# A change to a kernel

A Trainium2 kernel in Tile. Each change is traced through the code before it is run; then its result is given, and at the end why.

## The inputs

From the reference program:

~~~python
D_MODEL = 1024
BATCH = 1
SEQ = 256
DEPTH = 1
GRID_W = 64
CTX_LEN = 256
EPS = 1e-6
S5_WIDTH = D_MODEL
S5_GROUP = 16
S5_GROUPS = S5_WIDTH // S5_GROUP
S5_STATE = 64
S5_DT_MIN = 1e-3
S5_DT_MAX = 1e-1
SSD_WIDTH = 2 * D_MODEL
SSD_HEADDIM = 64
SSD_HEADS = SSD_WIDTH // SSD_HEADDIM
SSD_GROUPS = 8
SSD_HPG = SSD_HEADS // SSD_GROUPS
SSD_STATE = 128
SSD_CONV = 5
SSD_CHUNK = 128
SSD_CONV_DIM = SSD_WIDTH + 2 * SSD_GROUPS * SSD_STATE
SSD_DT_MIN = 1e-3
SSD_DT_MAX = 1e-1
IN_STATE_COLS = S5_WIDTH + SSD_CONV_DIM + 2 * SSD_HEADS
IN_COLS = IN_STATE_COLS + SSD_WIDTH + 2 * D_MODEL
IN_SPLITS = (S5_WIDTH, S5_WIDTH + SSD_CONV_DIM, IN_STATE_COLS, IN_STATE_COLS + SSD_WIDTH, IN_STATE_COLS + SSD_WIDTH + D_MODEL)
N_EXPERTS = 32
TOP_K = 4
D_EXPERT = D_MODEL
SWIGLU_ALPHA = 1.702
SWIGLU_LIMIT = 7.0
MOE_BLOCK = 128
kernel_name = 'hybrid_s5_ssd_moe_dit_block'
~~~

The reference program's inputs, by name, type and shape:

~~~text
x: float32 [1, 256, 1024]
c: float32 [1, 1024]
ctx: float32 [1, 256, 1024]
c_ctx: float32 [1024]
ada_w: float32 [1, 1024, 6144]
ada_b: float32 [1, 6144]
norm_mix_w: float32 [1, 1024]
w_in: float32 [1, 1024, 9280]
s5_lam_re: float32 [1, 2, 64, 64]
s5_lam_im: float32 [1, 2, 64, 64]
s5_log_dt: float32 [1, 2, 64]
s5_b_re: float32 [1, 2, 64, 64, 16]
s5_b_im: float32 [1, 2, 64, 64, 16]
s5_c_re: float32 [1, 2, 64, 16, 64]
s5_c_im: float32 [1, 2, 64, 16, 64]
s5_d: float32 [1, 1024]
s5_glu_w: float32 [1, 1024, 1024]
s5_glu_b: float32 [1, 1024]
ssd_conv_w: float32 [1, 5, 4096]
ssd_conv_b: float32 [1, 4096]
ssd_dt_bias: float32 [1, 2, 32]
ssd_a_log: float32 [1, 2, 32]
ssd_d: float32 [1, 32]
ssd_norm_w: float32 [1, 2048]
w_branch_a: float32 [1, 1024, 1024]
w_branch_b: float32 [1, 2048, 1024]
w_out: float32 [1, 1024, 1024]
norm_ffn_w: float32 [1, 1024]
router_w: float32 [1, 1024, 32]
router_b: float32 [1, 32]
moe_w_gate: float32 [1, 32, 1024, 1024]
moe_b_gate: float32 [1, 32, 1024]
moe_w_up: float32 [1, 32, 1024, 1024]
moe_b_up: float32 [1, 32, 1024]
moe_w_down: float32 [1, 32, 1024, 1024]
moe_b_down: float32 [1, 32, 1024]
final_norm_w: float32 [1024]
~~~

## The kernel

This version passes the check below. Parts that the changes do not touch are left out, as marked.

~~~python
import math
from contextlib import ExitStack
import concourse.bass as bass
import concourse.tile as tile
from concourse import mybir
from concourse.masks import make_identity
F32 = mybir.dt.float32
F32R = mybir.dt.float32r
BF16 = mybir.dt.bfloat16
I32 = mybir.dt.int32
U32 = mybir.dt.uint32
AF = mybir.ActivationFunctionType
ALU = mybir.AluOpType
ET = mybir.EngineType
PSUM = bass.MemoryType.PSUM
DRAM = bass.MemoryType.DRAM
P = 128
D = 1024
KD = D // P
NTOK = 256
EPS = 1e-6
NE = 32
NG = 8
CAP = 64
NBW = 11, 6
NW, NH, NL = 4, 3, 3
LOOK = 2
S5POS = 0, 1, 3, 5
PRIO = dict(gemm=-1, conv=-1, out=0, decay=0, vgen=0, states=0, wgen=0, tables=0, other=-1)
PACE = dict(out=1, decay=1, vgen=1, states=1, wgen=1, tables=1)
NEAR = 100
def bcast(ap, axis, n):
    a = ap.unsqueeze(axis)
    shape = list(a.shape)
    shape[axis] = n
    return a.to_broadcast(shape)
def build(tc, I, out, dbg=None, upto=99):
    nc = tc.nc
    dve, act, pe, pool, sp = nc.vector, nc.scalar, nc.tensor, nc.gpsimd, nc.sync
    dbg = dbg or (lambda name, ap: None)
    lo_late = dve
    es = ExitStack()
    const = es.enter_context(tc.tile_pool(name="const", bufs=1))
    dram = es.enter_context(tc.tile_pool(name="dram", bufs=1, space=DRAM))
    ident = const.tile([P, P], F32, name="ident")
    make_identity(nc, ident)
    ones = const.tile([P, P], F32, name="ones")
    pool.memset(ones, 1.0)
    def tri(name, base, cm, step, t=None):
        t = const.tile([P, P], F32, name=name) if t is None else t
        pool.affine_select(out=t, in_=ones, compare_op=ALU.is_ge, fill=0.0, base=base,
                           pattern=[[step, P]], channel_multiplier=cm)
        return t
    triUL = const.tile([P, 2, P], F32, name="triUL")
    triU = tri("triU", 0, -1, 1, triUL[:, 0])
    triL = tri("triL", 0, 1, -1, triUL[:, 1])
    triUs = tri("triUs", -1, -1, 1)
    triLs = tri("triLs", -1, 1, -1)
    epsc = const.tile([P, 1], F32, name="epsc")
    dve.memset(epsc, EPS)
    halfpi = const.tile([P, 1], F32, name="halfpi")
    dve.memset(halfpi, math.pi / 2)
    md = dram.tile([2, 4, 512], F32, name="md")
    def modrow(dst, v):
        act.dma_start(dst, md.rearrange("h j n -> (h j) n")[2 * v:2 * v + 2].rearrange("a n -> (a n)").partition_broadcast(P))
    late = ExitStack()
    L = late.enter_context(tc.tile_pool(name="late", bufs=1))
    W = late.enter_context(tc.tile_pool(name="wstream", bufs=NW))
    H = late.enter_context(tc.tile_pool(name="whi", bufs=NH))
    ps = late.enter_context(tc.tile_pool(name="ps", bufs=1, space=PSUM))
    front = ExitStack()
    F = front.enter_context(tc.tile_pool(name="front", bufs=1, side="right"))
    def mm_ps(name="mm"):
        return ps.tile([P, 512], F32, tag="mm", name=name, bufs=2)
    def aux_ps(name="aux"):
        return ps.tile([P, 512], F32, tag="aux", name=name, bufs=2)
    def s5_ps(name="s5"):
        return ps.tile([P, 512], F32, tag="s5", name=name, bufs=2)
    def y_ps(name="yps"):
        return ps.tile([P, 512], F32, tag=name, name=name, bufs=1)
    cc = F.tile([P, 2, KD], F32, name="cc")
    sp.dma_start(cc, I["ccol"])
    xall = [F.tile([P, D], F32, tag=("R", "et", "rt", "et")[t], name="xall", bufs=1 + t % 2) for t in range(4)]
    for t in range(4):
        act.dma_start(xall[t], (I["xp"], I["ctx"])[t // 2][t % 2 * P:t % 2 * P + P, :])
    s5p = F.tile([P, 3, 64], F32, tag="cv3", name="s5p", bufs=2)
    sp.dma_start(s5p, I["s5p"])
    def param(shape, src, name):
        t = F.tile(shape, F32, name=name)
        pool.dma_start(t, src)
        return t
    adab1 = param([P, 16], I["adab1"], "adab1")
    nmw = param([P, KD], I["nmw"], "nmw")
    wdt = F.tile([P, KD, 64], F32, tag="cv0", name="wdt", bufs=2)
    pool.dma_start(wdt, I["wdt"])
    arow = F.tile([P, 64], F32, tag="cv1", name="arow", bufs=2)
    pool.dma_start(arow, I["alog"].partition_broadcast(P))
    dtb = F.tile([P, 64], F32, tag="cv2", name="dtb", bufs=2)
    pool.dma_start(dtb, I["dtb"].partition_broadcast(P))
    cw = param([P, 32, 5], I["cw"], "cw")
    cbias = param([P, 32], I["cb"], "cbias")
    ssdd = param([P, 16], I["ssdd"], "ssdd")
    ssdn = param([P, 16], I["ssdn"], "ssdn")
    d4 = param([P, 16], I["s5d"], "d4")
    glub = param([P, 8], I["glub"], "glub")
    s5b = L.tile([P, 2, 64, 16], F32, tag="l8a", name="s5b")
    pool.dma_start(s5b, I["s5b"])
    sil = F.tile([P, 2, KD], F32, name="sil")
    act.activation(sil, cc, AF.Silu)
    scl = F.tile([P, KD, 32], F32, name="scl")
    dve.tensor_copy(scl[:, :, 0:16], bcast(sil[:, 0, :], 2, 16))
    dve.tensor_copy(scl[:, :, 16:32], bcast(sil[:, 1, :], 2, 16))
    ss = F.tile([P, 4], F32, name="ss")
    for t in range(4):
        junk = F.tile([P, D], F32, tag="xw1", name="junk")
        act.activation(junk, xall[t], AF.Square, accum_out=ss[:, t:t + 1])
    rstd = F.tile([P, 4], F32, name="rstd")
    act.activation(rstd, ss, AF.Sqrt, scale=1.0 / D, bias=epsc)
    dve.reciprocal(rstd, rstd)
    for t in range(4):
        dve.tensor_scalar(xall[t], xall[t], rstd[:, t:t + 1], None, op0=ALU.mult)
    xT = L.tile([P, KD, 512], F32, tag="ybT", name="xT")
    for k in range(KD):
        pt = (mm_ps, lambda: y_ps("y5"), mm_ps, lambda: y_ps("yps"))[k % 4]()
        for t in range(4):
            pe.transpose(pt[:, t * P:(t + 1) * P], xall[t][:, k * P:(k + 1) * P], ident)
        act.copy(xT[:, k], pt)
    s5 = {}
    def s5_discretise():
        lr, li, ld = s5p[:, 0, :], s5p[:, 1, :], s5p[:, 2, :]
        n = [0]
        both = F.tile([P, 32, 64], F32, tag="Y", name="s5small")
        E, small = both[:, 0:18].rearrange("p (a k) g -> p a k g", a=2), both[:, 18:32]
        def t():
            n[0] += 1
            return small[:, n[0] - 1, :]
# ... lines 137 to 144 left out
        act.activation(ex, x, AF.Exp)
        act.activation(th, x, AF.Tanh, scale=0.5)
        r8 = F.tile([P, 64], F32, name="r8")
        act.activation(r8, x, AF.Exp, scale=8.0)
        MAGIC = 12582912.0
        k = t()
# ... lines 151 to 159 left out
        ab = t()
        act.activation(sn, y, AF.Sin, scale=0.5)
        act.activation(ab, y, AF.Abs, scale=0.5)
        act.activation(cs, ab, AF.Sin, scale=-1.0, bias=halfpi)
        em = ex
        mask = F.tile([P, 64], I32, tag="rot", name="s5mask", bufs=2)
# ... lines 166 to 192 left out
        fri = F.tile([P, 2, 64], F32, tag="adab", name="s5f")
# ... lines 194 to 204 left out
        tw = F.tile([P, 4, 64], F32, tag="dg", name="s5tw")
        def cmul(o0, o1, a0, a1, b, nb):
            w = tw[:, :nb, :]
            ar, ai = E[:, 0, a0:a1, :], E[:, 1, a0:a1, :]
            br, bi = bcast(E[:, 0, b, :], 1, nb), bcast(E[:, 1, b, :], 1, nb)
            dve.tensor_mul(w, ai, bi)
            dve.tensor_mul(E[:, 0, o0:o1, :], ar, br)
            dve.tensor_sub(E[:, 0, o0:o1, :], E[:, 0, o0:o1, :], w)
            dve.tensor_mul(w, ai, br)
            dve.tensor_mul(E[:, 1, o0:o1, :], ar, bi)
            dve.tensor_add(E[:, 1, o0:o1, :], E[:, 1, o0:o1, :], w)
# ... lines 216 to 218 left out
        EP = L.tile([P, 2, 9, 64], F32, name="EP")
        pool.tensor_copy(EP[0:64], E[0:64])
        pool.tensor_copy(EP[64:128], E[64:128, :, ::-1, :])
        root = F.tile([P, 2, 64], F32, name="root")
# ... lines 223 to 244 left out
    s5["Bb"] = F.tile([P, 2, 66, 16], F32, name="Bb")
    pool.memset(s5["Bb"][:, :, 64:66, :], 0.0)
    def matvec(pe, dst, wt, c, k):
        for j in range(4):
            pe.matmul(dst[32 * j:32 * j + 32, c * P:(c + 1) * P], scl[:, k], wt[:, j * P:(j + 1) * P], start=(k == 0), stop=(k == KD - 1))
    def ada_tile(n):
        n %= NW + NH + NL
        if n < NW:
            return W.tile([P, 512], F32, tag="w", name="ada")
        return H.tile([P, 512], F32, tag="hl"[n >= NW + NH], name="ada", bufs=NH if n < NW + NH else NL)
    uh = [L.tile([P, 4, 512], F32R, tag=f"uh{i}", name=f"uh{i}") for i in range(2)]
    ul = [L.tile([P, 4, 512], F32R, tag=f"ul{i}", name=f"ul{i}") for i in range(2)]
    modc = F.tile([P, 2, 2, KD], F32, name="modc")
    sc1 = F.tile([P, 2, KD], F32, name="sc1")
    m1, m1t = aux_ps(), aux_ps()
    for c in range(4):
# ... lines 261 to 264 left out
        r1 = F.tile([P, P], F32, tag="us", name="r1")
# ... lines 266 to 271 left out
        for k in (2 * c, 2 * c + 1):
            h_, l_ = uh[k // 4][:, k % 4], ul[k // 4][:, k % 4]
            for wh in range(2):
                o = slice(wh * 256, wh * 256 + 256)
                a, b = sc1[:, wh, k:k + 1], modc[:, wh, 0, k:k + 1]
                act.activation(h_[:, o], xT[:, k, o], AF.Identity, scale=a, bias=b)
                dve.tensor_scalar(xT[:, k, o], xT[:, k, o], a, b, op0=ALU.mult, op1=ALU.add)
            dve.tensor_tensor(l_, xT[:, k], h_.bitcast(F32), op=ALU.subtract)
    def mm3(out, a, b, first, last):
        pe.matmul(out, a[0], b[0], start=first, stop=False)
        pe.matmul(out, a[0], b[1], start=False, stop=False)
        pe.matmul(out, a[1], b[0], start=False, stop=last)
    def split(src, lo):
        w = W.tile([P, 512], F32, tag="w", name="w")
        sp.dma_start(w, src)
        hi = H.tile([P, 512], F32R, tag="h", name="hi")
        act.copy(hi, w)
        low = H.tile([P, 512], F32R, tag="l", name="low", bufs=NL)
        lo.tensor_tensor(low, w, hi.bitcast(F32), op=ALU.subtract)
        return hi, low
    U_dram = [dram.tile([P, 8, 64], F32, name=f"U{ct}") for ct in range(8)]
    def column(src, x, n, lo):
        pt = mm_ps()
        nk = src.shape[1]
        for k in range(nk):
            kk = k % 4
            if kk == 0:
                w = split(src[:, k:k + 4].rearrange("p k c -> p (k c)"), lo)
            mm3(pt[:, 0:n], [a[:, kk * P:(kk + 1) * P] for a in w], x(k), k == 0, k == nk - 1)
        return pt
    def ux(n):
        return lambda k: (uh[k // 4][:, k % 4, 0:n], ul[k // 4][:, k % 4, 0:n])
    id16 = F.tile([P, 16], F32, name="id16")
# ... lines 305 to 307 left out
    def ssd_dt():
        act.activation(arow, arow, AF.Exp)
        wdh = H.tile([P, KD, 64], F32R, tag="h", name="wdh")
        act.copy(wdh, wdt)
        wdl = H.tile([P, KD, 64], F32R, tag="l", name="wdl", bufs=NL)
# ... lines 313 to 316 left out
        dtr = F.tile([64, 512], F32, tag="Ut", name="dtr")
# ... lines 318 to 322 left out
        dtt = F.tile([P, 4, 4, 64], F32, tag="et", name="dtt", bufs=2)
        dtt = [dtt[:, i] for i in range(4)] + [F.tile([P, 4, 64], F32, tag="xtok", name="dtq")]
        def tt():
            n[0] += 1
            return dtt[n[0]]
        x, e, s_, s2, q = tt(), tt(), tt(), tt(), tt()
        dve.tensor_tensor(x, pt[:, 0:256].rearrange("p (t c) -> p t c", t=4), bcast(dtb, 1, 4), op=ALU.add)
        act.activation(e, x, AF.Abs)
        act.activation(e, e, AF.Exp, scale=-1.0)
        dve.tensor_scalar(s_, e, 2.0, None, op0=ALU.add)
        dve.reciprocal(s_, s_)
# ... lines 334 to 340 left out
        dt = F.tile([P, 4, 64], F32, tag="dg", name="dt")
        dve.scalar_tensor_tensor(dt, q, 2.0, x, op0=ALU.mult, op1=ALU.add)
        dtA = F.tile([P, 4, 64], F32, tag="Cn", name="dtA")
# ... lines 344 to 351 left out
        arows = F.tile([64, 256], F32, tag="us", name="arows")
        act.copy(arows, pr[0:64, 0:256])
        acd = dram.tile([64, 256], F32, name="acd")
        act.dma_start(acd, arows)
        lnd = F.tile([P, 2, 64], F32, name="lnd")
        act.activation(lnd, dt[:, 0:2], AF.Ln)
        acs = F.tile([P, 2, 64], F32, name="acs")
# ... lines 359 to 370 left out
        wend = F.tile([P, 8, 32], F32, name="wend")
# ... lines 372 to 375 left out
    ybT = L.tile([P, 16, 256], F32, tag="ybT", name="ybT")
    gate = {}
    def mixers():
        plan = Plan(nc)
        pe, dve, act, pool, sp = plan.pe, plan.dve, plan.act, plan.pool, plan.sp
        tile_, mark, slot = plan.tile, plan.mark, plan.slot
# ... lines 382 to 384 left out
        def add(kind, src, n, *who):
            cols.append((kind, src, n, who))
# ... lines 387 to 398 left out
        def gemm():
            blocks = [(i, k) for i, c in enumerate(cols) for k in range(0, KD, 4)]
            seq, raw, cut = blocks, {}, {}
            def load(b):
                raw[b] = tile_(W, [P, 512], F32, "w", NW)
                i, k = b
                sp.dma_start(raw[b], cols[i][1][:, k:k + 4].rearrange("p k c -> p (k c)"))
            def parts_of(b):
                w = raw.pop(b)
                yield "act", w, slot("h", NH)
                hi = tile_(H, [P, 512], F32R, "h", NH)
                act.copy(hi, w)
                lo = dve if plan.clock["dve"] + 600 < plan.clock["pool"] + 1200 else pool
                yield lo.name, hi, slot("l", NL)
                low = tile_(H, [P, 512], F32R, "l", NL)
                lo.tensor_tensor(low, w, hi.bitcast(F32), op=ALU.subtract)
                cut[b] = hi, low
# ... lines 416 to 420 left out
            for n, b in enumerate(seq):
# ... lines 422 to 430 left out
                yield "pe", cut[b][0], cut[b][1]
                w = cut.pop(b)
                for kk in range(4):
                    a = [x[:, kk * P:(kk + 1) * P] for x in w]
# ... lines 435 to 444 left out
        def take(*who):
            i = where[who]
            return i, acc[i], ("col", i)
# ... lines 448 to 477 left out
        def sigmoids():
            for v in range(2):
                n = 4 - 2 * v
                tags = [(F, "et")] * 2 if v == 0 else [(L, "xl")] * 2 + [(L, "mb")] * 2
                for m in range(8):
                    yield "act", ("col", where["gate", v, m]), ("out", NG - 1), AF.Sigmoid
                    if m % n == 0:
                        t_ = tile_(tags[m // n][0], [P, n, 256], F32, tags[m // n][1], 2)
                    i, pt, _ = take("gate", v, m)
                    gate[v, m] = t_[:, m % n]
                    act.activation(gate[v, m], pt[:, 0:256], AF.Sigmoid)
                    mark(("free", i))
# ... lines 490 to 502 left out
        def outer(dst, a, b, negate, name):
            shape = list(dst.shape[2:])
            t1 = tile_(F, [P] + shape, F32, name, 1)
            ee, cc_ = [bcast(x, 3, shape[2]) for x in a], [bcast(x, 2, shape[1]) for x in b]
            dve.tensor_mul(t1, ee[1], cc_[1])
            yield "dve",
            dve.tensor_mul(dst[:, 0], ee[0], cc_[0])
            yield "dve",
            dve.tensor_sub(dst[:, 0], dst[:, 0], t1)
            yield "dve",
            t2 = tile_(F, [P] + shape, F32, name, 1)
            dve.tensor_mul(t2, ee[1], cc_[0])
            yield "dve",
            dve.tensor_mul(dst[:, 1], ee[0], cc_[1])
            yield "dve",
            if negate:
                dve.scalar_tensor_tensor(dst[:, 1], dst[:, 1], -1.0, t2, op0=ALU.mult, op1=ALU.subtract)
            else:
                dve.tensor_add(dst[:, 1], dst[:, 1], t2)
        Vs, Ss = {}, {}
        ys = []
        def vgen():
            for n in range(16):
                g0 = 4 * n
                plan.at("vgen", n / 16)
                if n:
                    yield "dve", ("turned", n - 1)
                V = tile_(F, [P, 2, 4, 16, 8], F32, "V", 1)
                yield "dve",
                yield from outer(V, [Bb[:, ri, g0:g0 + 4, :] for ri in range(2)],
                                 [EP[:, ri, 7::-1, g0:g0 + 4].rearrange("p t g -> p g t") for ri in range(2)], False, "vtv")
                Vs[n] = V
                mark(("V", n))
        tabs = {}
        def tables():
            for qt in range(4):
# ... lines 539 to 541 left out
                T = tile_(F, [P, 2, 16, 34], F32, "T")
                R = tile_(F, [P, 16, 64], F32, "R")
# ... lines 544 to 566 left out
        def states():
            for qt in range(4):
                yield "dve", ("T", qt)
                T, R = tabs.pop(qt)
                Y = tile_(F, [P, 2, 16, 64], F32, "Y")
# ... lines 572 to 619 left out
                S = tile_(L, [P, 2, 16, 32], F32, "l4a")
# ... lines 621 to 633 left out
        def outputs():
            for qt in range(4):
# ... lines 636 to 645 left out
                sd = dram.tile([16, 4, 4, 240], F32, name=f"strip{qt}")
# ... lines 647 to 681 left out
                def apply(b):
                    yield "pe", ("S", qt)
                    for ri in range(2):
                        for j in range(4):
                            pe.matmul(yb[32 * j:32 * j + 32, b * P:(b + 1) * P], Ss[qt][:, ri, 4 * j + b],
                                      Wts[b][:, ri, j].rearrange("p t h -> p (t h)"),
                                      start=(b == 0 and ri == 0), stop=False, skip_group_check=True)
# ... lines 689 to 730 left out
        def conv(first):
            for n in range(first, 4 * NG, 2):
# ... lines 733 to 738 left out
                o = tile_(F, [P, ns, 256], F32, f"cv{i}", 2)
                act.activation(o, pt, AF.Identity, scale=cw[:, ch, 2:3], bias=cbias[:, ch:ch + 1])
                for kk in (0, 1, 3, 4):
                    yield "dve", o
# ... lines 743 to 751 left out
        def gates_z():
            for g in range(NG):
                for i in range(2):
                    yield ("act", ("col", where["ssd", g, 4 + i]), AF.Silu) + ((("out", g - 2),) if g > 1 else ())
                    if i == 0:
                        zt = cv[g, 4] = tile_(F, [P, 2, 256], F32, "zt", 2)
                    c, pt, _ = take("ssd", g, 4 + i)
                    act.activation(zt[:, i, :], pt[:, 0:256], AF.Silu)
                    mark(("free", c))
                mark(("z", g))
# ... lines 762 to 783 left out
        def aux():
            return tile_(ps, [P, 512], F32, "aux", 2, True)
        def ssd():
            for g in range(NG):
                plan.at("out", g / NG)
                h4 = slice(4 * g, 4 * g + 4)
                def scale(dst, src, i):
                    dve.tensor_tensor(dst.rearrange("p a (h c) -> p a h c", h=4), src.rearrange("p a (h c) -> p a h c", h=4),
                                      bcast(wend[:, i:i + 2, h4], 3, 64), op=ALU.mult)
                def tokens(s_):
                    px = aux()
                    for c_ in range(2):
                        for i in range(2):
                            pe.transpose(px[:, c_ * 256 + i * P:c_ * 256 + (i + 1) * P], cv[g, i][:, s_, c_ * P:(c_ + 1) * P], ident)
                    return px.rearrange("p (c x) -> p c x", c=2)
# ... lines 799 to 801 left out
                xw = tile_(F, [P, 4, 256], F32, "xw1")
                scale(xw[:, 0:2], px, 0)
                yield "dve", px
                scale(xw[:, 2:4], px, 2)
                yield "pe", slot("aux", 2), ("cv", g, 2)
                BT = cv[g, 2]
# ... lines 808 to 814 left out
                CT = cv[g, 3]
# ... lines 816 to 832 left out
                xw0 = tile_(F, [P, 2, 256], F32, "xw1")
                scale(xw0, px, 4)
                yield "act", pS
                pv = tile_(L, [P, 2, 2, 256], F32, "bt")
# ... lines 837 to 841 left out
                yield "dve", pv
                scale(pv[:, :, 1], pv[:, :, 0], 6)
                yield "dve", pL
                dve.tensor_add(pv[:, :, 1], pv[:, :, 1], pL.rearrange("p (d c) -> p d c", d=2))
                py = tile_(ps, [P, 512], F32, "yps", 1, True)
                for d_ in range(2):
                    yield "dve", ("dec", 2 * g + d_), cbm
                    rt, et = dec.pop(2 * g + d_)
                    for c_ in range(2):
                        ev = et[:, :, c_ * P:(c_ + 1) * P]
# ... lines 852 to 884 left out
                rs = tile_(F, [P, 2], F32, "rs", 2)
                act.activation(rs, pn[:, 0:2], AF.Sqrt, scale=1.0 / 256, bias=epsc)
                yield "dve", rs
                dve.reciprocal(rs, rs)
# ... lines 889 to 921 left out
    def parts(name, tags, src):
        if len(tags) > 1:
            h_, l_ = (L.tile([P, 8, 256], F32R, tag=tags[i], name=name + "hl"[i]) for i in range(2))
        else:
            both = L.tile([P, 2, 8, 256], F32R, tag=tags[0], name=name)
            h_, l_ = both[:, 0], both[:, 1]
        for i in range(4):
            o = slice(2 * i, 2 * i + 2)
            act.copy(h_[:, o], src[:, o])
            dve.tensor_tensor(l_[:, o], src[:, o], h_[:, o].bitcast(F32), op=ALU.subtract)
        return lambda k: (h_[:, k], l_[:, k])
    yx = parts("y", ("uh0", "uh1"), yT)
    yah = L.tile([P, 8, 256], F32R, tag="ul0", name="yah")
    yal = L.tile([P, 8, 256], F32R, tag="ul1", name="yal")
    for m in range(8):
        pt = column(I["glu"][m], yx, 256, lo_late)
        sg = F.tile([P, 256], F32, tag=("us", "Ut")[m % 2], name="sg")
# ... lines 939 to 942 left out
    mT = L.tile([P, 8, 256], F32, tag="l8a", name="mT")
# ... lines 944 to 949 left out
    keep = es.enter_context(tc.tile_pool(name="keep", bufs=1, side="right", reuse_waits="tile"))
    h2 = keep.tile([P, 2, D], F32, name="h2")
    bst = [keep.tile([96, D], BF16, name=f"bst{i}") for i in range(3)]
    oneh = keep.tile([96, NE], BF16, name="oneh")
    for s_ in range(3):
        dve.tensor_copy(oneh[32 * s_:32 * s_ + 32, :], ident[32 * s_:32 * s_ + 32, 32 * s_:32 * s_ + 32])
    for i in range(3):
        bt = L.tile([96, D], F32, tag="bt", name="mbias")
# ... lines 958 to 966 left out
    BW = es.enter_context(tc.tile_pool(name="moew", bufs=NBW[0], side="right", reuse_waits="tile"))
# ... lines 968 to 975 left out
    gm = L.tile([P, D], F32, tag="l4a", name="gm")
    modrow(gm, 0)
    for h in range(4):
        wt = [split(I["wo"][h][:, 2 * i:2 * i + 2].rearrange("p k c -> p (k c)"), lo_late) for i in range(4)]
        hs = slice(256 * h, 256 * h + 256)
        xlat = L.tile([P, 2, 256], F32, tag="xl", name="xlat", bufs=2)
# ... lines 982 to 990 left out
    dbg("h2", h2)
    late.close()
    M = es.enter_context(tc.tile_pool(name="moe", bufs=1, reuse_waits="tile"))
    experts.more = es.enter_context(tc.tile_pool(name="moew2", bufs=NBW[1], reuse_waits="tile"))
    moe(tc, I, out, dbg, M, BW, ident, ones, triUs, epsc, modrow, h2, oneh, bst, experts)
    es.close()
LOG = None
class Plan:
    SETS = {AF.Silu: 1, AF.Exp: 2, AF.Sqrt: 3, AF.Sigmoid: 4, AF.Gelu_apprx_tanh: 5}
    def __init__(self, nc):
        self.clock = dict.fromkeys(("pe", "dve", "act", "pool", "sp", "dma"), 0.0)
        self.ready, self.used, self.slots, self.psum = {}, {}, {}, set()
        self.last, self.table, self.streams, self.writer, self.pos = 0.0, 0, [], {}, {}
        self.pe, self.dve, self.act, self.pool, self.sp = (
            Planned(self, name, eng) for name, eng in
            (("pe", nc.tensor), ("dve", nc.vector), ("act", nc.scalar), ("pool", nc.gpsimd), ("sp", nc.sync)))
    def tile(self, pool, shape, dt, tag, bufs=1, psum=False):
        t = pool.tile(shape, dt, tag=tag, name=tag, bufs=bufs)
        self.ready[t.name] = self.slot(tag, bufs)
        self.slots.setdefault(tag, []).append(t.name)
        if psum:
            self.psum.add(t.name)
        return t
    def slot(self, tag, bufs):
        of = self.slots.get(tag, [])
        return self.used.get(of[-bufs], 0.0) if len(of) >= bufs else 0.0
    def mark(self, name):
        self.ready[name] = self.last
    def add(self, stream, prio):
        self.streams.append((prio, stream))
    def when(self, step):
        eng, *needs = step
        t = self.clock[eng]
        for n in needs:
            if isinstance(n, (int, float)):
                t = max(t, n)
            elif isinstance(n, tuple):
                if n not in self.ready:
                    return None
                t = max(t, self.ready[n])
            elif isinstance(n, AF):
                t += 1300 * (self.SETS.get(n, self.table) != self.table)
            else:
                t = max(t, self.ready.get(key(n), 0.0))
        return t
    def run(self):
        live = []
        for name, gen in self.streams:
            step = next(gen, None)
            if step is not None:
                live.append([name, gen, step])
        while live:
            times = [self.when(e[2]) for e in live]
            first = min(t for t in times if t is not None)
            eng = live[times.index(first)][2][0]
            among = [e for e, t in zip(live, times) if t is not None and t <= first + NEAR and e[2][0] == eng]
            e = min(among, key=self.rank)
            e[2] = next(e[1], None)
            if e[2] is None:
                live.remove(e)
    def at(self, name, fraction):
        self.pos[name] = fraction
    def rank(self, e):
        name = e[0]
        return PRIO[name] + PACE.get(name, 0) * (self.pos.get(name, 0) - self.pos.get("gemm", 0))
def key(x):
    return getattr(x, "tensor", x).name
class Planned:
    def __init__(self, plan, name, eng):
        self.plan, self.name, self.eng = plan, name, eng
    def __getattr__(self, op):
        fn, plan, name = getattr(self.eng, op), self.plan, self.name
        def call(*args, **kw):
            aps = [a for a in (*args, *kw.values()) if hasattr(a, "shape")]
            out, ins = aps[0], aps[1:]
            n = math.prod(out.shape[1:])
            start = max([plan.clock[name]] + [plan.ready.get(key(a), 0.0) - 60 * (plan.writer.get(key(a)) == name) for a in aps])
            if op == "dma_start":
                plan.clock[name] = start + 60
                plan.clock["dma"] = max(plan.clock["dma"], start + 500) + max(math.prod(out.shape) * 4 / 360, 450)
                end = plan.clock["dma"] + 1600
            else:
                cost = self.cost(op, args, kw, out, ins, n)
                end = plan.clock[name] = start + cost
                end += 60
            for a in aps:
                plan.used[key(a)] = max(plan.used.get(key(a), 0.0), end)
            plan.ready[key(out)] = end
            plan.writer[key(out)] = name if op != "dma_start" else None
            plan.last = end
            r = fn(*args, **kw)
            if LOG is not None: LOG.append((name, start, end, op, key(out), r))
            return r
        return call
    def cost(self, op, args, kw, out, ins, n):
        plan, name = self.plan, self.name
        if name == "pe":
            wide = ins[0]
            m = math.prod(wide.shape[1:])
            part = 0.25 if m <= 32 else 0.5 if m <= 64 else 1
            if op == "transpose":
                return 109 * wide.shape[0] / P
            return max(n, 16) * (4 if ins[1].dtype == F32 else 1) * 0.42 * part
        if name == "act":
            f = next((a for a in args if isinstance(a, AF)), None)
            table = plan.SETS.get(f, plan.table)
            switch, plan.table = 1280 * (table != plan.table), table
            return 60 + 0.85 * n + switch
        if name == "pool":
            return 80 + 2.2 * n
        if op == "tensor_tensor_scan":
            return 63 + 2.1 * n
        if op == "reciprocal":
            return 63 + 6.3 * n
        fast = op in ("tensor_copy", "tensor_scalar") and not any(key(a) in plan.psum for a in (out, *ins))
        return 63 + (0.52 if fast else 1.05) * n
def rms_rows(nc, pl, src, epsc, name):
    T = src.shape[1]
    ss = pl.tile([P, T], F32, name=name + "ss")
    for t in range(T):
        junk = pl.tile([P, D], F32, tag="xe", name=name + "junk", bufs=2)
        nc.scalar.activation(junk, src[:, t], AF.Square, accum_out=ss[:, t:t + 1])
    nc.scalar.activation(ss, ss, AF.Sqrt, scale=1.0 / D, bias=epsc)
    nc.vector.reciprocal(ss, ss)
    return ss
class Shared:
    def __init__(self, M, pst):
        self.M, self.pst, self.got, self.banks = M, pst, {}, {}
    def sb(self, tag, cols, bufs=1, dt=F32):
        if tag not in self.got:
            self.got[tag] = self.M.tile([P, cols], dt, tag=tag, name=tag, bufs=bufs)
        return self.got[tag]
    def ps(self, key, tag, bufs):
        if key not in self.banks:
            self.banks[key] = self.pst(tag, bufs)
        return self.banks[key]
def moe(tc, I, out, dbg, M, BW, ident, ones, triUs, epsc, modrow, h2, oneh, bst, load):
    nc = tc.nc
    dve, act, pe, pool, sp = nc.vector, nc.scalar, nc.tensor, nc.gpsimd, nc.sync
    es = ExitStack()
    ps = es.enter_context(tc.tile_pool(name="moeps", bufs=1, space=PSUM, reuse_waits="tile"))
    def pst(tag, bufs):
        return ps.tile([P, 512], F32, tag=tag, name="p_" + tag, bufs=bufs)
    nfw = M.tile([P, D], F32, tag="ye", name="nfw", bufs=1)
    act.dma_start(nfw, I["nfw"].partition_broadcast(P))
    wsc = M.tile([P, D], F32, tag="gf", name="wsc", bufs=1)
    modrow(wsc, 2)
    dve.scalar_tensor_tensor(wsc, wsc, 1.0, nfw, op0=ALU.add, op1=ALU.mult)
    shf = M.tile([P, D], F32, tag="ye", name="shf", bufs=1)
    modrow(shf, 1)
    r = rms_rows(nc, M, h2, epsc, "f")
    xf = load.more.tile([P, 2, D], F32, tag="w", name="xf")
    xh = M.tile([P, 2, D], F32R, tag="xh", name="xh")
    xl = M.tile([P, 2, D], F32R, name="xl")
    for t in range(2):
        dve.scalar_tensor_tensor(xf[:, t], h2[:, t], r[:, t:t + 1], wsc, op0=ALU.mult, op1=ALU.mult)
        dve.tensor_add(xf[:, t], xf[:, t], shf)
    dbg("xf", xf)
    rw = M.tile([P, KD, NE], F32, tag="oST", name="rw")
    act.dma_start(rw, I["rw"])
    rb = M.tile([P, NE], F32, name="rb")
    act.dma_start(rb, I["rb"].partition_broadcast(P))
    xfT = []
    for k in range(0, KD, 2):
        pt = pst("gu", 2)
        for kk in range(2):
            for t in range(2):
                pe.transpose(pt[:, kk * 256 + t * P:kk * 256 + (t + 1) * P], xf[:, t, (k + kk) * P:(k + kk + 1) * P], ident)
        if k % 4 == 0:
            xfT.append(M.tile([P, 4, 256], F32, tag="xe", name="xfT", bufs=2))
        act.copy(xfT[k // 4][:, k % 4:k % 4 + 2].rearrange("p k t -> p (k t)"), pt)
    plT = pst("t", 2)
    for k in range(KD):
        pe.matmul(plT[0:NE, 0:256], rw[:, k], xfT[k // 4][:, k % 4], start=(k == 0), stop=(k == KD - 1))
    lgT = M.tile([NE, 256], F32, tag="oSg", name="lgT")
    act.copy(lgT, plT[0:NE, 0:256])
    pl = pst("t", 2)
    for t in range(2):
        pe.transpose(pl[:, t * NE:(t + 1) * NE], lgT[:, t * P:(t + 1) * P], ident[0:NE, 0:NE])
    lg = M.tile([P, 2, NE], F32, name="lg")
    dve.tensor_tensor(lg, pl[:, 0:2 * NE].rearrange("p (t e) -> p t e", t=2), bcast(rb, 1, 2), op=ALU.add)
    dbg("lg", lg)
    for t in range(2):
        act.copy(xh[:, t], xf[:, t])
        pool.tensor_tensor(xl[:, t], xf[:, t], xh[:, t].bitcast(F32), op=ALU.subtract)
    iot = M.tile([P, NTOK], F32, name="iot")
    pool.iota(iot, pattern=[[1, NTOK]], base=0, channel_multiplier=0, allow_small_or_imprecise_dtypes=True)
    v8 = M.tile([P, 2, 8], F32, name="v8")
    i8 = M.tile([P, 2, 8], U32, name="i8")
    i8f = M.tile([P, 2, 8], F32, name="i8f")
    ge = M.tile([P, 2, 4], F32, name="ge")
    nm = M.tile([P, 2], F32, name="nm")
    sm = M.tile([P, 2], F32, name="sm")
    gate = M.tile([P, 2, NE], F32, name="gate")
    sel = M.tile([P, 2, NE], F32, name="sel")
    for t in range(2):
        dve.max(v8[:, t], lg[:, t])
        dve.max_index(i8[:, t], v8[:, t], lg[:, t])
    dve.tensor_copy(i8f, i8)
    dve.tensor_scalar(nm, v8[:, :, 0], -1.0, None, op0=ALU.mult)
    oh = M.tile([P, 2, 4, NE], F32, tag="oxu", name="oh")
    dve.tensor_tensor(oh, bcast(bcast(iot[:, 0:NE], 1, 4), 1, 2), bcast(i8f[:, :, 0:4], 3, NE), op=ALU.is_equal)
    dve.tensor_add(sel, oh[:, :, 0], oh[:, :, 1])
    dve.tensor_add(gate, oh[:, :, 2], oh[:, :, 3])
    dve.tensor_add(sel, sel, gate)
    for t in range(2):
        act.activation(ge[:, t], v8[:, t, 0:4], AF.Exp, bias=nm[:, t:t + 1], accum_out=sm[:, t:t + 1])
    dve.reciprocal(sm, sm)
    pr = pst("t", 2)
    pe.matmul(pr[:, 0:NE], triUs, sel[:, 0], start=True, stop=True)
    pe.matmul(pr[:, NE:2 * NE], triUs, sel[:, 1], start=True, stop=False)
    pe.matmul(pr[:, NE:2 * NE], ones, sel[:, 0], start=False, stop=True)
    pe.matmul(pr[:, 2 * NE:3 * NE], ones, sel[:, 0], start=True, stop=False)
    pe.matmul(pr[:, 2 * NE:3 * NE], ones, sel[:, 1], start=False, stop=True)
    posm = M.tile([P, 2, NE], F32, name="posm")
    dve.scalar_tensor_tensor(posm.rearrange("p t e -> p (t e)"), pr[:, 0:2 * NE], 1.0, sel.rearrange("p t e -> p (t e)"),
                             op0=ALU.add, op1=ALU.mult)
    dve.tensor_scalar(posm, posm, 1.0, None, op0=ALU.subtract)
    pos3 = M.tile([P, 2, NE // 2, 3], F32, name="pos3")
    pv = posm.rearrange("p t (q j) -> p t q j", j=2)
    dve.tensor_copy(pos3[:, :, :, 0:2], pv)
    dve.tensor_copy(pos3[:, :, :, 2:3], pv[:, :, :, 0:1])
    for t in range(2):
        dve.tensor_scalar(ge[:, t], ge[:, t], sm[:, t:t + 1], None, op0=ALU.mult)
    dve.tensor_tensor(oh, oh, bcast(ge, 3, NE), op=ALU.mult)
    dve.tensor_add(oh[:, :, 0], oh[:, :, 0], oh[:, :, 1])
    dve.tensor_add(oh[:, :, 2], oh[:, :, 2], oh[:, :, 3])
    dve.tensor_add(gate, oh[:, :, 0], oh[:, :, 2])
    cnt = M.tile([1, NE], I32, name="cnt")
    dve.tensor_copy(cnt, pr[0:1, 2 * NE:3 * NE])
    dbg("posm", posm)
    dbg("gate", gate)
    gf = M.tile([P, D], F32, tag="gf", name="gf")
    modrow(gf, 3)
    wts = load.wts
    def gemm(dst, e, i, lhs, c):
        nq = P // c
        n = D // nq
        for q in range(nq):
            pe.matmul(dst[c * q:c * q + c, 0:n], oneh[:, e:e + 1].to_broadcast([96, c]), bst[i][:, n * q:n * q + n],
                      start=True, stop=False)
        for k in range(KD):
            for q in range(nq):
                w, o = wts[e, i, (k * D + n * q) // load.unit], (k * D + n * q) % load.unit
                pe.matmul(dst[c * q:c * q + c, 0:n], lhs(k), w[:, o:o + n], start=False, stop=(k == KD - 1))
    def swiglu(pg, pu, g_, s_, u_):
        dve.tensor_scalar(g_, pg, 7.0, None, op0=ALU.min)
        sg = act.activation(s_, g_, AF.Sigmoid, scale=1.702)
        dve.tensor_scalar(u_, pu, -7.0, 7.0, op0=ALU.max, op1=ALU.min)
        dve.scalar_tensor_tensor(u_, u_, 1.0, g_, op0=ALU.add, op1=ALU.mult)
        return sg, dve.tensor_mul(u_, u_, s_)
    class Pair:
        def __init__(self, e0):
            self.e0 = e0
            S = self.S = M.tile([P, 2, 3, CAP], F32R, tag="S", name="S", bufs=2)
            dve.tensor_tensor(S, bcast(bcast(iot[:, 0:CAP], 1, 3), 1, 2), bcast(pos3[:, :, e0 // 2], 3, CAP), op=ALU.is_equal)
            self.Xe = M.tile([P, KD, P], F32, tag="xe", name="xe", bufs=2)
            for k0 in range(0, KD, 4):
# ... lines 1249 to 1257 left out
        def slots(self):
# ... lines 1259 to 1263 left out
            self.ST = M.tile([P, 2, 2, P], F32, tag="ST", name="ST", bufs=1)
# ... lines 1265 to 1270 left out
            self.gs = M.tile([P, 2, 2], F32, tag="gs", name="gs", bufs=2)
            dve.tensor_copy(self.gs.rearrange("p o j -> p (o j)"), pg[:, 0:4])
            self.y = M.tile([P, 2, 512], F32, tag="ye", name="ye")
        def inner(self, j):
            e = self.e0 + j
            pg, pu = pst("gu", 2), pst("gu", 2)
            def xe(k):
                return self.Xe[:, k, j * CAP:(j + 1) * CAP]
            gemm(pg, e, 0, xe, CAP)
            gemm(pu, e, 1, xe, CAP)
            g_, s_, u_ = (M.tile([P, 512], F32, tag=n, name=n) for n in ("ag", "as", "au"))
            self.u = u_
            return swiglu(pg, pu, g_, s_, u_)
        def outer(self, j):
            e = self.e0 + j
            u_ = self.u
            pa = pst("t", 2)
            for q in range(4):
                pe.transpose(pa[:, q * P:(q + 1) * P], u_[:, q * P:(q + 1) * P], ident)
            aT = M.tile([P, 4, 2, CAP], F32, tag="aT", name="aT")
            act.copy(aT.rearrange("p a b s -> p (a b s)"), pa)
            if j == 0:
                self.slots()
            py = pst("y", 2)
            for q in range(2):
                pe.matmul(py[64 * q:64 * q + 64], oneh[:, e:e + 1].to_broadcast([96, CAP]), bst[2][:, 512 * (q ^ j):512 * (q ^ j) + 512],
                          start=True, stop=False)
            for k in range(KD):
                for q in range(2):
                    c = k * D + 512 * (q ^ j)
                    pe.matmul(py[64 * q:64 * q + 64], aT[:, k % 4, k // 4], wts[e, 2, c // load.unit][:, c % load.unit:c % load.unit + 512],
                              start=False, stop=(k == KD - 1))
            self.py = py
        def scale(self, j):
            for nh in range(2):
                rows = slice(64 * (nh ^ j), 64 * (nh ^ j) + 64)
                dve.scalar_tensor_tensor(self.y[rows, nh], self.py[rows], self.gs[rows, nh, j:j + 1], gf[rows, 512 * nh:512 * nh + 512],
                                         op0=ALU.mult, op1=ALU.mult)
        def scatter(self, t):
            for nh in range(2):
                pc = pst("sc", 2)
                pe.matmul(pc, self.ST[:, nh, t], self.y[:, nh], start=True, stop=True)
                ya = h2[:, t, 512 * nh:512 * nh + 512]
                dve.tensor_add(ya, ya, pc)
    def extra_in(e, base, c, T):
        nq = P // c
        n = D // nq
        nb = n // P
        S = T.sb("oS", 128).rearrange("p (t s) -> p t s", t=2)[:, :, 0:c]
        Sg = T.sb("oSg", 256).rearrange("p (t q s) -> p t q s", t=2, q=nq)
        i_ = iot[:, base:base + c]
        for t in range(2):
            dve.tensor_scalar(S[:, t], i_, posm[:, t, e:e + 1], None, op0=ALU.is_equal)
        for t in range(2):
            dve.tensor_scalar(Sg[:, t], bcast(i_, 1, nq), posm[:, t, e:e + 1], gate[:, t, e:e + 1], op0=ALU.is_equal, op1=ALU.mult)
        pt = T.ps("t0", "t", 2)
        m = 0
        for t in range(2):
            for x in (xh, xl):
                for q in range(nq):
                    pe.matmul(pt[c * q:c * q + c, 0:n], S[:, t], x.bitcast(F32)[:, t, n * q:n * q + n], start=(m == 0), stop=(m == 3))
                m += 1
        xt = T.sb("oaT", 512)[:, 0:n]
        act.copy(xt, pt[:, 0:n])
        pt = T.ps("t1", "t", 2)
        for b in range(nb):
            pe.transpose(pt[:, b * P:(b + 1) * P], xt[:, b * P:(b + 1) * P], ident)
        xu = T.sb("oxu", 512)[:, 0:n]
        act.copy(xu, pt[:, 0:n])
        Xe = xu.rearrange("p (b q s) -> p b q s", b=nb, q=nq)
        pg, pu = T.ps("g", "gu", 2), T.ps("u", "gu", 2)
        gemm(pg, e, 0, lambda k: Xe[:, k % nb, k // nb], c)
        gemm(pu, e, 1, lambda k: Xe[:, k % nb, k // nb], c)
        pt = T.ps("t0", "t", 2)
        for t in range(2):
            pe.transpose(pt[:, t * P:(t + 1) * P], Sg[:, t].rearrange("p q s -> p (q s)"), ident)
        ST = T.sb("oST", 256)
        act.copy(ST, pt[:, 0:256])
        g_, s_ = (T.sb(nm_, 512)[:, 0:n] for nm_ in ("ag", "as"))
        swiglu(pg[:, 0:n], pu[:, 0:n], g_, s_, xu)
    def extra_out(e, c, T):
        nq = P // c
        n = D // nq
        nb = n // P
        ST, u_ = T.sb("oST", 256), T.sb("oxu", 512)
        pa = T.ps("t1", "t", 2)
        for b in range(nb):
            pe.transpose(pa[:, b * P:(b + 1) * P], u_[:, b * P:(b + 1) * P], ident)
        aT = T.sb("oaT", 512)[:, 0:n]
        act.copy(aT, pa[:, 0:n])
        aT = aT.rearrange("p (b q s) -> p b q s", b=nb, q=nq)
        py = T.ps("t0", "t", 2)
        gemm(py, e, 2, lambda k: aT[:, k % nb, k // nb], c)
        ys = u_[:, 0:n]
        for q in range(nq):
            o = slice(c * q, c * q + c)
            dve.tensor_mul(ys[o], py[o, 0:n], gf[o, n * q:n * q + n])
        per = 512 // n
        banks = [T.ps(*b, 2) for b in (("sc0", "sc"), ("sc1", "sc"), ("t1", "t"), ("t0", "t"))]
        for t0 in range(0, 2, per):
            for t in range(t0, t0 + per):
                for q in range(nq):
                    o = slice(c * q, c * q + c)
                    pe.matmul(banks[t0 * nq + q][:, (t - t0) * n:(t - t0 + 1) * n], ST[o, t * P:(t + 1) * P], ys[o], start=True, stop=True)
            for q in range(nq):
                ya = h2[:, t0:t0 + per, n * q:n * q + n]
                dve.tensor_add(ya, ya, banks[t0 * nq + q].rearrange("p (t n) -> p t n", t=per))
    engs = [ET.PE, ET.Activation, ET.DVE]
    levels = (CAP, 32), (96, 32), (128, 64), (192, 64)
    def deeper(e, n, rest, T):
        if rest:
            base, c = rest[0]
            with tc.If(n > base):
                extra_in(e, base, c, T)
                extra_out(e, c, T)
                deeper(e, n, rest[1:], T)
    pair = Pair(0)
    last = None
    for e in range(NE):
        this = pair
        load.until(e + 1, sum(NBW))
        n = nc.values_load(cnt[0:1, e:e + 1], engines=engs, min_val=0, max_val=NTOK)
        T = Shared(M, pst)
        this.inner(e % 2)
        if e % 2 == 0 and last:
            for t in range(2):
                last.scatter(t)
        if e % 2 and e + 1 < NE:
            last, pair = pair, Pair(e + 1)
        with tc.If(n > CAP):
            extra_in(e, *levels[0], T)
        this.outer(e % 2)
        with tc.If(n > CAP):
            T.banks = {}
            extra_out(e, 32, T)
            deeper(e, n, levels[1:], T)
        this.scale(e % 2)
    ss = M.tile([P, 2], F32, name="oss")
    act.activation(ss, epsc.to_broadcast([P, 2]), AF.Sqrt)
    fnw = M.tile([P, D], F32, tag="xe", name="fnw", bufs=2)
    act.dma_start(fnw, I["fnw"].partition_broadcast(P))
    for t in range(2):
        pair.scatter(t)
        junk = M.tile([P, D], F32, tag="xe", name="junk", bufs=2)
        act.activation(junk, h2[:, t], AF.Square, accum_out=ss[:, t:t + 1])
        act.activation(ss[:, t:t + 1], ss[:, t:t + 1], AF.Sqrt, scale=1.0 / D, bias=epsc)
        dve.reciprocal(ss[:, t:t + 1], ss[:, t:t + 1])
        dve.scalar_tensor_tensor(h2[:, t], h2[:, t], ss[:, t:t + 1], fnw, op0=ALU.mult, op1=ALU.mult)
        sp.dma_start(out[t * P:(t + 1) * P, :], h2[:, t])
    es.close()
class Loads:
    def __init__(self, nc, I, BW, unit):
        self.nc, self.I, self.BW, self.unit = nc, I, BW, unit
        self.wts, self.n = {}, 0
        self.per = KD * D // unit
        self.order = [(e, i, u) for e in range(NE) for i in range(3) for u in range(self.per)]
    def until(self, e, ahead):
        while self.n < min(3 * self.per * (e - 1) + ahead, len(self.order)):
            e_, i, u = self.order[self.n]
            self.n += 1
            pool = self.BW if (self.n - 1) % sum(NBW) < NBW[0] else self.more
            w = pool.tile([P, self.unit], F32, tag="w", name="mw")
            src = self.I[("mg", "mu", "md")[i]][e_].rearrange("p k n -> p (k n)")
            self.nc.sync.dma_start(w, src[:, u * self.unit:(u + 1) * self.unit])
            self.wts[e_, i, u] = w
def layout(inp):
    import numpy as np
    def c(a):
        return np.ascontiguousarray(a)
    A = {}
    x = np.asarray(inp["x"])[0]
    A["xp"] = c(x.reshape(4, 64, D).transpose(1, 0, 2).reshape(NTOK, D))
    A["ctx"] = c(np.asarray(inp["ctx"])[0])
    cv, ccv = np.asarray(inp["c"])[0], np.asarray(inp["c_ctx"])
    A["ccol"] = c(np.stack([cv.reshape(KD, P).T, ccv.reshape(KD, P).T], axis=1))
    aw = np.asarray(inp["ada_w"])[0].reshape(KD, P, 6 * D)
    A["ada1"] = c(aw[:, :, 0:2048].reshape(KD, P, 2, 4, 2, P).transpose(3, 1, 0, 2, 4, 5).reshape(4, P, KD, 4, P))
    A["ada2"] = c(aw[:, :, 2048:].reshape(KD, P, 2, 4, 4, P).transpose(2, 4, 1, 0, 3, 5))
    ab = np.asarray(inp["ada_b"])[0]
    A["adab1"] = c(ab[:2048].reshape(16, P).T)
    A["adab2"] = c(ab[2048:].reshape(2, 4, 512))
    A["nmw"] = c(np.asarray(inp["norm_mix_w"])[0].reshape(KD, P).T)
    wi = np.asarray(inp["w_in"])[0].reshape(KD, P, -1)
    def tiles(cols):
        return wi[:, :, cols].reshape(KD, P, -1, P).transpose(2, 1, 0, 3)
    t_s5 = tiles(slice(0, 1024))
    A["ws5"] = c(t_s5)
    t_x, t_b, t_c = tiles(slice(1024, 3072)), tiles(slice(3072, 4096)), tiles(slice(4096, 5120))
    A["wdt"] = c(wi[:, :, 5120:5184].transpose(1, 0, 2))
    t_z = tiles(slice(5184, 7232))
    A["wg"] = c(np.stack([np.stack([t_x[2 * g], t_x[2 * g + 1], t_b[g], t_c[g], t_z[2 * g], t_z[2 * g + 1]])
                          for g in range(NG)]))
    A["wgate"] = c(tiles(slice(7232, 9280)).reshape(2, 8, P, KD, P))
    s = {k: np.asarray(inp["s5_" + k])[0] for k in
         ("lam_re", "lam_im", "log_dt", "b_re", "b_im", "c_re", "c_im", "d", "glu_w", "glu_b")}
    def q(a):
        return a.transpose(0, 2, 1).reshape(P, 64)
    A["s5p"] = c(np.stack([q(s["lam_re"]), q(s["lam_im"]), np.repeat(s["log_dt"], 64, axis=0)], axis=1))
    A["s5b"] = c(np.stack([s[k].transpose(0, 2, 1, 3).reshape(P, 64, 16) for k in ("b_re", "b_im")], axis=1))
    A["s5c"] = c(np.stack([s[k].transpose(0, 3, 1, 2).reshape(P, 4, 2, 2, 4, 16) for k in ("c_re", "c_im")], axis=1)
                 .transpose(0, 2, 5, 1, 3, 4, 6).reshape(P, 4, 4, 2, 4, 16))
    d4 = s["d"].reshape(4, 2, 2, 4, 16).transpose(1, 2, 4, 0, 3).reshape(4, 16, 16)
    A["s5d"] = c(np.concatenate([d4, d4], axis=1).reshape(P, 16))
    A["cw"] = c(np.asarray(inp["ssd_conv_w"])[0].T.reshape(32, P, 5).transpose(1, 0, 2))
    A["cb"] = c(np.asarray(inp["ssd_conv_b"])[0].reshape(32, P).T)
    A["dtb"] = c(np.asarray(inp["ssd_dt_bias"])[0].reshape(64))
    A["alog"] = c(np.asarray(inp["ssd_a_log"])[0].reshape(64))
    A["ssdd"] = c(np.repeat(np.asarray(inp["ssd_d"])[0], 64).reshape(16, P).T)
    A["ssdn"] = c(np.asarray(inp["ssd_norm_w"])[0].reshape(16, P).T)
    def wtile(w, nk, cols):
        return c(w.reshape(nk, P, -1, cols).transpose(2, 1, 0, 3))
    A["glu"] = wtile(s["glu_w"], KD, 128)
    A["glub"] = c(s["glu_b"].reshape(KD, P).T)
    A["wa"] = wtile(np.asarray(inp["w_branch_a"])[0], KD, 128)
    A["wb"] = wtile(np.asarray(inp["w_branch_b"])[0], 16, 128)
    A["wo"] = wtile(np.asarray(inp["w_out"])[0], KD, 256)
    A["nfw"] = c(np.asarray(inp["norm_ffn_w"])[0])
    A["fnw"] = c(np.asarray(inp["final_norm_w"]))
    A["rw"] = c(np.asarray(inp["router_w"])[0].reshape(KD, P, NE).transpose(1, 0, 2))
    A["rb"] = c(np.asarray(inp["router_b"])[0])
    for n, k in (("mg", "moe_w_gate"), ("mu", "moe_w_up"), ("md", "moe_w_down")):
        A[n] = c(np.asarray(inp[k])[0].reshape(NE, KD, P, D).transpose(0, 2, 1, 3))
    A["mb"] = c(np.stack([np.asarray(inp[k])[0] for k in ("moe_b_gate", "moe_b_up", "moe_b_down")]))
    return A
def kernel(**inputs):
    import numpy as np
    import concourse.bacc as bacc
    from concourse.bass_utils import run_bass_kernel_spmd
    arrays = {"in_" + k: v for k, v in layout(inputs).items()}
    nc = bacc.Bacc("TRN2", target_bir_lowering=False, num_devices=1)
    I = {k[3:]: nc.dram_tensor(k, v.shape, mybir.dt.from_np(v.dtype), kind="ExternalInput").ap()
         for k, v in arrays.items()}
    out = nc.dram_tensor("out", (NTOK, D), F32, kind="ExternalOutput").ap()
    with tile.TileContext(nc) as tc:
        build(tc, I, out)
    r = run_bass_kernel_spmd(nc, [arrays], core_ids=[0])
    o = r.results[0]["out"]
    return np.ascontiguousarray(o.reshape(64, 4, D).transpose(1, 0, 2)).reshape(1, NTOK, D)
~~~

## The check

Each version is built for the chip and then run in the instruction-level simulator with its race detector on. The run must end, and the outputs must be finite and agree with the reference within bounds. A version can fail by a data race, a semaphore race, a deadlock, NaN or inf, wrong values, a read of memory that it has not written, or a refusal by the build. The simulator fills memory that was never written with NaN and refuses most reads of bytes that still belong to an earlier tile. Tile gives a tile its slot at its first write; tiles of one tag take their slots in the order in which the code first writes them, while other ready work may be reordered; a deadlock over slots is found when the kernel is built.

## Change 1, to the kernel above

~~~diff
--- before.py
+++ after.py
@@ -25,6 +25,7 @@
 NBW = 11, 6
 NW, NH, NL = 4, 3, 3
 LOOK = 2
+LATE = 2
 S5POS = 0, 1, 3, 5
 PRIO = dict(gemm=-1, conv=-1, out=0, decay=0, vgen=0, states=0, wgen=0, tables=0, other=-1)
 PACE = dict(out=1, decay=1, vgen=1, states=1, wgen=1, tables=1)
@@ -1385,26 +1386,34 @@
                 extra_out(e, c, T)
                 deeper(e, n, rest[1:], T)
     pair = Pair(0)
-    last = None
+    last = before = None
     for e in range(NE):
         this = pair
         load.until(e + 1, sum(NBW))
         n = nc.values_load(cnt[0:1, e:e + 1], engines=engs, min_val=0, max_val=NTOK)
         T = Shared(M, pst)
+        late = e >= NE - LATE
+        if not late:
+            with tc.If(n > CAP):
+                extra_in(e, *levels[0], T)
+        if before:
+            before.scale(1 - e % 2)
+        before = this
         this.inner(e % 2)
         if e % 2 == 0 and last:
             for t in range(2):
                 last.scatter(t)
         if e % 2 and e + 1 < NE:
             last, pair = pair, Pair(e + 1)
-        with tc.If(n > CAP):
-            extra_in(e, *levels[0], T)
+        if late:
+            with tc.If(n > CAP):
+                extra_in(e, *levels[0], T)
         this.outer(e % 2)
         with tc.If(n > CAP):
             T.banks = {}
             extra_out(e, 32, T)
             deeper(e, n, levels[1:], T)
-        this.scale(e % 2)
+    this.scale(1)
     ss = M.tile([P, 2], F32, name="oss")
     act.activation(ss, epsc.to_broadcast([P, 2]), AF.Sqrt)
     fnw = M.tile([P, D], F32, tag="xe", name="fnw", bufs=2)
~~~

### Trace

1. The diff, hunk by hunk.
 - Hunk 1 adds the constant `LATE = 2`. It touches no buffer.
 - Hunk 2a changes `last = None` to `last = before = None`.
 - Hunk 2b issues `extra_in(e, *levels[0], T)` under its `tc.If(n > CAP)` ahead of `this.inner` when `e < 30`. It touches PSUM tags `t` and `gu`, and SBUF tags `oS`, `oSg`, `oaT`, `oxu`, `oST`, `ag`, `as`.
 - Hunk 2c calls `before.scale(1 - e % 2)` one trip late. It touches `self.py` (tag `y`), `self.gs` and `self.y` (tag `ye`).
 - Hunk 2d keeps the old place of `extra_in` for e = 30 and 31.
 - Hunk 2e moves the last `scale` behind the loop as `this.scale(1)`.

2. Does the deferred scale use the right j and the right `py`?
 - Trip e=0: `before` is None, so nothing is scaled. `outer(0)` sets `Pair(0).py`.
 - Trip e=1: `before` is `Pair(0)` and j = 1-1 = 0. `self.py` is still the one from `outer(0)`, because `outer(1)` comes later in the trip.
 - Trip e=2: `before` is the same `Pair(0)` and j = 1, with `py` from `outer(1)`.
 - Trip e=31: `Pair(30).scale(0)` runs, and after the loop `this` is `Pair(30)` with j = 1.
 The indices agree on every trip.

3. Is `y` complete before it is scattered? At e=2, `before.scale(1)` is written ahead of `last.scatter(t)`, where `last` is `Pair(0)`. `Pair(0).y` is then filled in both halves: j=0 writes rows 64·nh, and j=1 writes rows 64·(nh^1). The final `pair.scatter(t)` follows `this.scale(1)`. The next `y` on `ye` is created in `slots` at e=2's `outer(0)` and first written at e=3, after those reads. This holds.

4. Does holding `py` longer exhaust tag `y`? It has two slots. `py(e)` is read by the scale at trip e+1, ahead of `outer(e+1)`'s `py`, so at most one is waiting at that point. The body of `slots` is partly left out, so its own PSUM tag is not known, but no printed line contradicts this.

5. Are expert e's weights present for the earlier `extra_in`? `load.until(e + 1, sum(NBW))` still precedes it. Its count, `3 * per * e + 17`, is unchanged, and every read of an older expert's weights is still written before it. The deferred scale reads no weights. Where `unit` is set is left out, but the move does not change that relation.

6. PSUM in the moved block. `extra_in` takes `t0` and `t1` on `t`, then `g` and `u` on `gu`. Its last uses are the `act.copy(ST, pt[:, 0:256])` read of `t0` and swiglu's reads of `pg` and `pu`. Afterwards `inner` takes two fresh `gu` tiles. Are the old ones touched again? `T.banks = {}` stands ahead of `extra_out`, so `extra_out` and `deeper` ask for new tiles. The `gu` and `t` slots from the moved block can therefore be released before `inner` and `outer` need them.

7. SBUF tags that `extra_in` shares with `inner`. `extra_in` has `g_, s_ = (T.sb(nm_, 512)[:, 0:n] for nm_ in ("ag", "as"))`. `inner` has `M.tile([P, 512], F32, tag=n, name=n) for n in ("ag", "as", "au")`. Both draw from pool `M` with `bufs=1`, so `ag` is one slot and `as` is one slot.

8. Is T's `ag` tile finished once the moved `extra_in` ends? `Shared.sb` is `if tag not in self.got: ...` followed by `return self.got[tag]`, so one tile per tag lasts for the whole life of T. The reset before `extra_out` is `T.banks = {}`; it clears `banks`, not `got`. Then `deeper(e, n, levels[1:], T)` calls `extra_in(e, 96, 32, T)`, and later the levels at 128 and 192, with the same T. Each calls `T.sb("ag", 512)` and receives the tile made by the first `extra_in`. `swiglu` writes it again with `dve.tensor_scalar(g_, pg, ...)`, and likewise `as` with `act.activation(s_, ...)`. These accesses are traced at build time whether or not the runtime condition holds.

9. The tile order on tag `ag` at trip e=0, in the new code:
 - T.ag(0) is first written in `extra_in(0, 64, 32, T)`.
 - inner.ag(0) is first written in `inner(0)` and needs the single slot.
 - T.ag(0) is accessed again in `deeper`, at bases 96, 128 and 192.
 A tile's release depends on all its accessors, so T.ag(0) is released only after `deeper`'s last use. The first write of inner.ag(0) therefore waits for `deeper`.

10. Could `deeper` be scheduled ahead of `inner` to break this? It sits inside the second `tc.If(n > CAP)`, which is scheduled as one unit with `extra_out(e, 32, T)`. That block takes new tiles on tag `t` (`t1`, then `t0`), and tiles of one tag are first written in code order. `outer(0)`'s `pa = pst("t", 2)` precedes them, so `pa` must be written first. It is written by `pe.transpose(pa[...], u_[...], ident)` from `u_`, which `inner`'s `swiglu` produces with `op1=ALU.mult` on inner's `g_`, then with `s_`. So `deeper` needs `pa`, `pa` needs inner.ag(0), and inner.ag(0) needs the release that follows `deeper`. This is a closed cycle, and `as` closes a second one.

11. Does the old order avoid it? There inner.ag(e) is written and consumed by `swiglu` first, then T.ag(e) takes the slot. `outer`, `extra_out` and `deeper` take no new `ag`, and inner.ag(e+1) comes after `deeper`. No tile on the tag stands between T's uses. Trips 30 and 31 keep that order; trips 0 to 29 do not.

12. The other T tags: `oS`, `oSg`, `oaT`, `oxu` and `oST` are not used by the printed lines of `inner`, `outer` or `Pair` (`outer` uses `aT`, a different tag, and `Pair` uses `ST`). `xu` and `ST` thus survive from the early `extra_in` to `extra_out`. Only `ag` and `as` collide.

13. Weighing: the deferred scale closes on its indices and single pending bank. The moved `extra_in` leaves T's `ag` and `as` live across `inner`, which wants the same one-slot tags. The cycle is present at e=0 on every schedule and independent of data, so it should be met while the kernel is built, before any value is computed. The forecast is a slot deadlock.

Verdict before the run: it deadlocks (chance of passing: 4 in 100).

### Result

The version deadlocked.

~~~text
DeadlockException: Deadlock detected!
Tile mw_9632 (needed by I-9633, InstDMACopy from kernel.py::1443) is waiting for a slot of tag 'w' of pool 'moew' (bufs=11); all of that tag's slots are held by mw_8800, mw_8802, mw_8804, mw_8806, mw_8808, mw_8810, mw_8812, mw_8814, mw_8816, mw_8818, mw_8820.
Tile p_y_10545 (needed by I-10546, InstMatmult from kernel.py::1297) is waiting for a slot of tag 'y' of pool 'moeps' (bufs=2); all of that tag's slots are held by p_y_9199, p_y_9878.
Tile mw_9654 (needed by I-9655, InstDMACopy from kernel.py::1443) is waiting for a slot of tag 'w' of pool 'moew2' (bufs=6); all of that tag's slots are held by mw_8991, mw_8993, mw_8995, mw_8997, mw_8999, mw_9001.
Tile S_11178 (needed by I-11179, InstTensorTensor from kernel.py::1247) is waiting for a slot of tag 'S' (without tag= or offset=, a tile's tag is its name) of pool 'moe' (bufs=2); all of that tag's slots are held by S_8952, S_9832.
Tile ag_9169 (needed by I-9172, InstTensorScalarPtr from kernel.py::1238) is waiting for a slot of tag 'ag' (without tag= or offset=, a tile's tag is its name) of pool 'moe' (bufs=1); all of that tag's slots are held by ag_9124.
If the tiles on a line above must be live at the same time, raise bufs= for their tag or give some of them another tag.
  line 1513, in kernel: with tile.TileContext(nc) as tc:
~~~

## Trying a fix

Steps 7 to 10 found it: ag_9169, `inner`'s, waits at line 1238 on the one slot that ag_9124, T's, holds until `deeper`. A repair must end T's `ag` and `as` before `inner`, keeping one shared tile inside the second `tc.If`; the reset before `extra_out` does both.

~~~diff
--- before.py
+++ after.py
@@ -1412,4 +1412,6 @@
         with tc.If(n > CAP):
             T.banks = {}
+            for tag in ("ag", "as"):
+                del T.got[tag]
             extra_out(e, 32, T)
             deeper(e, n, levels[1:], T)
~~~

T's first `ag` and `as` now end with swiglu in the moved block, `inner` takes the slots next, and `deeper` asks for one new pair shared by levels 96, 128 and 192, as it already does with `g` and `u`. No slot count or space grows; `oxu` and `oST` keep their values for `extra_out`. The risks are tiles first written inside a nested `tc.If`, and left-out lines that might hold a bank. Neither looks likely to fail. Chance of passing: 88 in 100.

The patched version passed the check.

The pass confirms that T's `ag` and `as` may end with the first `extra_in`; `as` was not tested alone, and the patched version was not run on a chip. The patch cures the fault for the check. The early `extra_in` and the deferred scale both stay, and nothing is given up. "A repair must end T's `ag` and `as` before `inner`" is too strict: the message also offers a higher `bufs=` or another tag.

## Why change 1 failed

Tag `ag` of pool `moe` has bufs=1, and a tile keeps its slot until its last access; `as` has the same shape. The release rests on all accessors, and `Shared.sb` keeps returning one tile while `T.got` holds it.

In the passing kernel `inner` used `ag` and `as` before T took them, and no other tile of those tags came between T's uses. The waits on `w`, `y` and `S` are likely later work queued behind this one.

On a chip. The build stops while the instructions are being ordered, so no program exists and nothing reaches a chip.

The trace in hindsight. Steps 8 to 10 decided it. Of the trace's numbers, the bases 96, 128 and 192, the load count `3 * per * e + 17` and the one-slot tags hold.

The result confirms `ag`; `as` is not named in it. Step 4 left open the unseen PSUM tag in `slots`; the message does list tag `y` among its waits, but the patched version keeps the deferred scale and passes, so that wait was likely a consequence. Step 5 rested on a `unit` whose setting is not printed; the pass leaves no sign of trouble there. The run of the patched version showed no second fault.

To carry over. When a block that caches tiles by tag is moved ahead of code that allocates tiles of the same tags, and those tags have too few slots to hold both, check whether any later call still reaches the cached tile, and whether the reset between them clears the SBUF cache as well as the PSUM banks.
